# A change to a kernel

A Trainium2 kernel in raw Bass. Each change is traced through the code before it is run; then its result is given, and at the end why.

## The inputs

From the reference program:

~~~python
D_MODEL = 1024
BATCH = 1
SEQ = 1024
DEPTH = 1
DEC_BATCH = 1
DEC_SEQ = 64
PAST_LEN = 512
CHUNK = 64
CONV_W = 4
D_RNN = 1024
RG_BLOCKS = 8
RG_BW = D_RNN // RG_BLOCKS
RG_C = 8.0
D_ML = 2 * D_MODEL
H_ML = 8
DH_IN = D_ML // H_ML
DK = 128
DV = 256
D_FF = 4 * D_MODEL
EPS = 1e-6
IN_SIZES = (D_RNN, D_RNN, D_ML, D_ML, H_ML, H_ML, D_MODEL, D_MODEL)
D_IN_TOTAL = 2 * D_RNN + 2 * D_ML + 2 * H_ML + 2 * D_MODEL
kernel_name = 'hawk_mlstm_parallel_streaming_step'
~~~

The reference program's inputs, by name, type and shape:

~~~text
x_prompt: float32 [1, 1024, 1024]
x_sample: float32 [1, 64, 1024]
state_rglru_conv: float32 [1, 1, 3, 1024]
state_rglru_h: float32 [1, 1, 1024]
state_mlstm_conv: float32 [1, 1, 3, 2048]
state_mlstm_C: float32 [1, 1, 8, 256, 128]
state_mlstm_n: float32 [1, 1, 8, 128]
state_mlstm_m: float32 [1, 1, 8]
norm_mix: float32 [1, 1024]
w_in: float32 [1, 1024, 8208]
b_if: float32 [1, 16]
conv_rglru_w: float32 [1, 4, 1024]
conv_rglru_b: float32 [1, 1024]
rglru_wa: float32 [1, 8, 128, 128]
rglru_ba: float32 [1, 1024]
rglru_wx: float32 [1, 8, 128, 128]
rglru_bx: float32 [1, 1024]
rglru_lambda: float32 [1, 1024]
conv_mlstm_w: float32 [1, 4, 2048]
conv_mlstm_b: float32 [1, 2048]
mlstm_wq: float32 [1, 8, 256, 128]
mlstm_wk: float32 [1, 8, 256, 128]
mlstm_wv: float32 [1, 8, 256, 256]
w_branch_a: float32 [1, 1024, 1024]
w_branch_b: float32 [1, 2048, 1024]
w_out: float32 [1, 1024, 1024]
norm_mlp: float32 [1, 1024]
w_mlp_up: float32 [1, 1024, 4096]
w_mlp_down: float32 [1, 4096, 1024]
norm_final: float32 [1024]
~~~

## The kernel

This version passes the check below. Parts that the changes do not touch are left out, as marked.

~~~python
from contextlib import ExitStack
import numpy as np
import concourse.bass as bass
from concourse import mybir
F32 = mybir.dt.float32
F32R = mybir.dt.float32r
ACT = mybir.ActivationFunctionType
ALU = mybir.AluOpType
P = 128
D_MODEL = 1024
SEQ = 1024
DEC_SEQ = 64
# ... lines 13 to 50 left out
GROUPS = D_FF // D_MODEL
# ... lines 52 to 85 left out
UP_GROUPS = GROUPS
DOWN_GROUPS = GROUPS - 1
ALL_GROUPS = UP_GROUPS + DOWN_GROUPS
# ... lines 89 to 129 left out
XC, R, I, TH, G, SQ, H, GG = range(8)
# ... lines 131 to 138 left out
def build(nc, x_t, small_d, rowmask_d, w_d, c0_d, rows_d, mixa_d, y_d, conv_d, hlast_d, c_d, n_d, m_d):
# ... lines 140 to 154 left out
    acc = sb("acc", [P, KB, COLS])
# ... lines 156 to 330 left out
    def weights_at(group, r):
        if isinstance(group, int) and group < UP_GROUPS:
            first, second = W_MLP + 32 * group + 2 * r, W_MLP + 32 * group + 2 * (r + 4)
        else:
            first = 32 * group + (W_MLP - 32 * UP_GROUPS + 16 + 4 * r)
# ... lines 336 to 348 left out
    def hid_out(group, r):
        rows = 2 * r
        if isinstance(group, int) and group == UP_GROUPS - 1:
            return acc[:, rows, FIRST], acc[:, rows, SECOND], acc[:, rows + 1, FIRST], acc[:, rows + 1, SECOND]
        return [hid_q[r % 2][:, j, :] for j in range(4)]
    def hid_free(group, r):
        if isinstance(group, int) and group == UP_GROUPS - 1:
# ... lines 356 to 386 left out
    def _(sp):
# ... lines 388 to 476 left out
        with sp.Fori(1, UP_GROUPS - 1) as group:
# ... lines 478 to 487 left out
        for group in range(UP_GROUPS - 1, ALL_GROUPS):
# ... lines 489 to 510 left out
    def _(pool):
# ... lines 512 to 554 left out
        def unit(group, r, final=False):
# ... lines 556 to 588 left out
        for c in range(2 * KB):
# ... lines 590 to 592 left out
            elif c == 1:
                pool.wait_ge(s_mm, index(ALL_GROUPS - 1, 3, P7) + 1)
            elif c == 6:
                pool.wait_ge(s_mm, index(ALL_GROUPS - 1, 3, P3) + 1)
            elif c == 10:
                pool.wait_ge(s_mm, PRODUCTS)
            elif c == 14:
# ... lines 600 to 611 left out
    def _(pe):
        def weight_block(slot, k, last_k, chunk, ws, off, last, rhs_hi, rhs_lo, before=None, done=None):
# ... lines 614 to 624 left out
            elif k == last_k and done is not None:
                mm.then_inc(done, 1)
        def product(slot, blocks, rhs_hi, rhs_lo, before=None, done=None):
# ... lines 628 to 724 left out
        def head(h):
# ... lines 726 to 734 left out
            def scores(c):
# ... lines 736 to 738 left out
                elif c == 1:
# ... lines 740 to 841 left out
        def unit(group, r, ready, ready_next, final=False):
# ... lines 843 to 874 left out
        def group_of(group, first, following_first=None, final=False):
# ... lines 876 to 890 left out
        with pe.Fori(1, UP_GROUPS - 1) as group:
            group_of(group, None)
        group_of(UP_GROUPS - 1, None, by_pair(1))
        for group in range(UP_GROUPS, ALL_GROUPS):
            v = group - UP_GROUPS + 1
# ... lines 896 to 925 left out
    def _(act):
# ... lines 927 to 1136 left out
        def gate_on(n):
            if n < 2:
                act.wait_ge(s_dr[n], (A_GB, B_GB)[n] - 4)
            elif n in EARLY:
# ... lines 1141 to 1242 left out
        def store_last(r):
            u = 4 * (UP_GROUPS - 1) + r
            act.wait_ge(h_sq, 4 * u + 4)
            act.wait_ge(h_sqv, 2 * u + 2)
            rows = slice(2 * r, 2 * r + 2)
            act.dma_start(hid_d[r:KB:4].rearrange("b p c -> p b c"), acc[:, rows, :]).then_inc(h_st[r % 2], 16)
# ... lines 1249 to 1291 left out
                a(last_x[:, b, 0, :], last_x[:, b, 1, :].bitcast(F32), ACT.Copy, s_nhi)
        def free1(group, r):
            u = 4 * group + r
            if isinstance(group, int) and group > UP_GROUPS:
                act.wait_ge(h_add, ADDS * (u - 4 * UP_GROUPS - 4) + 2)
            else:
                act.wait_ge(s_q, QUARTERS * u + 3)
        def unit(group, r, between=None, final=False):
            u, n = 4 * group + r, following(group, r)
            between = between if between is not None else (lambda step: None)
            act.wait_ge(w_add, 4 * u + 2)
            w_form(group, r, P7, raw21)
            between(0)
            if not final:
                act.wait_ge(r_raw11, 16 * u + 32)
                w_form(group, r, P1, raw11)
            between(1)
            act.wait_ge(w_add, 4 * u + 4)
            w_form(group, r, P3, wsum[:])
            between(2)
            act.wait_ge(r_raw22[r % 2], 32 * group + (16 * (r // 2) + 16))
            w_form(group, r, P4, raw22s[r % 2])
            between(3)
            if not final:
                act.wait_ge(w_add, 4 * u + 5)
                w_form(*n, P5, wsum[:])
                between(4)
                act.wait_ge(s_mm, index(group, r, P1) + 1)
                free1(group, r)
                copy1(u + 1, bank(group, r, P1))
                act.wait_ge(w_add, 4 * u + 7)
                w_form(*n, P6, wsum[:])
                between(5)
                act.wait_ge(r_raw12, 16 * u + 32)
                w_form(*n, P2, raw12)
                between(6)
        act.wait_ge(w_add, 2)
        w_form(0, 0, P7, raw21)
        t3_hi()
        act.wait_ge(r_raw11, 32)
        w_form(0, 0, P1, raw11)
        b22_hi()
        act.wait_ge(w_add, 4)
        w_form(0, 0, P3, wsum[:])
        act.wait_ge(r_raw22[0], 16)
        w_form(0, 0, P4, raw22s[0])
        t4_hi()
        relu2(0, 0, 0)
        act.wait_ge(w_add, 5)
        w_form(0, 1, P5, wsum[:])
        relu2(0, 0, 1)
        act.wait_ge(s_mm, index(0, 0, P1) + 1)
        free1(0, 0)
        copy1(1, bank(0, 0, P1))
        act.wait_ge(w_add, 7)
        w_form(0, 1, P6, wsum[:])
        act.wait_ge(r_raw12, 32)
        w_form(0, 1, P2, raw12)
        def hid(group, r, prev, late_sums=(1, 2, 3)):
            def between(step):
                if step in late_sums[0:3]:
                    for i in range(3):
                        if late_sums[i] == step:
                            sum_hi(*prev, i)
                if step == 4:
                    relu2(group, r, 0)
                    relu2(group, r, 1)
                elif step == 5 and isinstance(group, int) and group == 0 and r in (1, 2):
                    norm_out(r)
                elif step == 6:
                    store(*prev)
            return between
        for r in range(1, 4):
            unit(0, r, hid(0, r, (0, r - 1), (3, 4, 4) if r == 1 else (1, 2, 3)))
        def up_group(group):
            for r in range(4):
                unit(group, r, hid(group, r, (group, r - 1) if r else (group - 1, 3)))
        with act.Fori(1, UP_GROUPS - 1) as group:
            up_group(group)
        def last_hid(group, r, step):
# ... lines 1372 to 1380 stand in the diff
        def operands(group, r, step):
            v = group - UP_GROUPS + 2
            if v <= DOWN_GROUPS:
                if (r, step) == (2, 5):
                    load_raw(v, 0)
                elif (r, step) == (3, 1):
                    raw_hi(v, 0)
                    act.wait_ge(s_mm, index(group, r, P5) + 1)
                    load_split(v, T1)
                elif (r, step) == (3, 2):
                    act.wait_ge(s_mm, index(group, r, P6) + 1)
                    load_split(v, T2)
                elif (r, step) == (3, 3):
                    act.wait_ge(s_mm, index(group, r, P2) + 1)
                    load_raw(v, 1)
                elif (r, step) == (3, 4):
                    act.wait_ge(s_mm, index(group, r, P7) + 1)
                    load_raw(v, 2)
                elif (r, step) == (3, 6):
                    raw_hi(v, 1)
                    act.wait_ge(s_mm, index(group, r, P3) + 1)
                    load_raw(v, 3)
            elif (r, step) == (2, 5):
                load_last(0)
            elif (r, step) == (3, 1):
                last_hi(0)
                act.wait_ge(s_mm, index(group, r, P5) + 1)
                load_last(1)
            elif (r, step) == (3, 2):
                act.wait_ge(s_mm, index(group, r, P6) + 1)
                load_last(2)
            elif (r, step) == (3, 3):
                last_hi(1)
                act.wait_ge(s_mm, index(group, r, P2) + 1)
                load_last(3)
                last_hi(2)
                last_hi(3)
            if (r, step) == (0, 0) and v > 1:
                raw_hi(v - 1, 2)
            if (r, step) == (0, 1) and v > 1:
                raw_hi(v - 1, 3)
                act.wait_ge(s_mm, index(group, r, P5))
                load_split(v - 1, T4)
        def late(group, r):
            def between(step):
                last_hid(group, r, step)
                operands(group, r, step)
            return between
        for group in range(UP_GROUPS - 1, ALL_GROUPS):
            for r in range(4):
                unit(group, r, late(group, r), final=(group, r) == (ALL_GROUPS - 1, 3))
        nc.scalar.activation(warm[:], eps_c[:], ACT.Sqrt).then_inc(s_warm, 1)
        def final(t, n):
            lo, hi = LAST_TILES[t]
            q = KB * t + n
            act.wait_ge(f_acc, q + 1)
            if q >= 2:
                act.wait_ge(s_ssum, 2 * KB - 1 + q - 1)
            a(sq[:, q % 2, 0:hi - lo], acc[:, n, lo:hi], ACT.Square, s_sq)
            act.wait_ge(s_sq, 2 * KB + q + 1)
            a(acc[:, n, lo:hi], acc[:, n, lo:hi], ACT.Copy, f_gain, scale=gain3(n))
        def last_std(t):
            lo, hi = LAST_TILES[t]
            act.wait_ge(s_norm, 3 + t + 1)
            nc.scalar.activation(rstd[:, lo:hi], ps[:, 6 + t % 2, 0:hi - lo], ACT.Sqrt, scale=1.0 / D_MODEL,
                                 bias=eps_c[:, 0:1]).then_inc(s_std, 1)
        for t in range(TILES):
            for n in range(KB):
                final(t, n)
                if t and n == 2:
                    last_std(t - 1)
        last_std(TILES - 1)
    @block.vector
    def _(dve):
        V = nc.vector
        def stt(out, in0, scalar, in1, op0, op1, inc):
            V.scalar_tensor_tensor(out, in0, scalar, in1, op0, op1).then_inc(inc, 1)
        def tt(out, in0, in1, op, inc):
            V.tensor_tensor(out, in0, in1, op).then_inc(inc, 1)
        dve.sem_inc(r_ylo, FREE)
# ... lines 1461 to 1502 left out
        for k, step in enumerate(steps[1:]):
            dve.wait_ge(s_spv, k + 1)
            step().then_inc(s_spv, 1)
# ... lines 1506 to 1656 left out
        def xm(h, chunk, drained, between=lambda step: None):
# ... lines 1658 to 1664 left out
            for cb in range(2):
                other = between if cb else (lambda step: None)
# ... lines 1667 to 1710 left out
        def head(h, last):
# ... lines 1712 to 1737 left out
            for c in range(NCH):
# ... lines 1739 to 1744 left out
                elif c < NCH - 1:
# ... lines 1746 to 1944 left out
        def up_unit(group, r, prev, extra=None):
            q = hid_out(group, r)
            extra = extra if extra is not None else (lambda step: None)
            hid21(*prev)
            last_sum(*prev)
            dve.wait_ge(s_q, QUARTERS * (4 * group + r))
            partials(group, r)
            sums_lo(*prev)
# ... lines 1953 to 1979 left out
        def recip(step):
            w = slice(step * COLS // 3, (step + 1) * COLS // 3)
# ... lines 1982 to 1989 left out
        with dve.Fori(1, UP_GROUPS - 1) as group:
# ... lines 1991 to 2001 left out
        def operands(group, r, step):
            v = group - UP_GROUPS + 2
            if v <= DOWN_GROUPS:
                f = {(3, 1): B11, (3, 4): B21, (3, 5): T3}.get((r, step))
                if f is not None:
                    raw_lo(v, f)
            else:
                i = {(3, 1): 0, (3, 2): 1, (3, 3): 2, (3, 4): 3}.get((r, step))
                if i is not None:
                    last_lo(i)
            if v > 1 and (r, step) == (0, 1):
                raw_lo(v - 1, B22)
        group = UP_GROUPS - 1
# ... lines 2015 to 2041 left out
        def mixed(u, part, half, n, count, done):
# ... lines 2043 to 2047 left out
            dve.wait_ge(h_add, ADDS * (u - 4 * UP_GROUPS - 4) + done)
        group = UP_GROUPS
# ... lines 2050 to 2067 left out
        for group in range(UP_GROUPS + 1, ALL_GROUPS):
# ... lines 2069 to 2120 left out
        for t in range(TILES):
            for n in range(KB):
# ... lines 2123 to 2127 left out
                elif t:
# ... lines 2129 to 2239 left out
~~~

## The check

Each version is built for the chip and then run in the instruction-level simulator with its race detector on. The run must end, and the outputs must be finite and agree with the reference within bounds. A version can fail by a data race, a semaphore race, a deadlock, NaN or inf, wrong values, a read of memory that it has not written, or a refusal by the build. The simulator fills memory that was never written with NaN and refuses most reads of bytes that still belong to an earlier tile.

## Change 1, to the kernel above

~~~diff
--- before.py
+++ after.py
@@ -1372,9 +1372,13 @@
             prev = (group, r - 1) if r else (group - 1, 3)
             if prev[0] < UP_GROUPS - 1:
                 hid(group, r, prev)(step)
-            elif prev[0] == UP_GROUPS - 1:
-                if step == 2:
+            elif prev[0] == UP_GROUPS - 1 or (group, r) == (UP_GROUPS, 1):
+                if step == 2 and prev[1] < 2:
                     store_last(prev[1])
+                elif (group, r, step) == (UP_GROUPS, 0, 5):
+                    store_last(2)
+                elif (group, r, step) == (UP_GROUPS, 1, 2):
+                    store_last(3)
                 elif step == 4 and group == UP_GROUPS - 1:
                     relu2(group, r, 0)
                     relu2(group, r, 1)
~~~

### Trace

1. Single hunk, in `last_hid` on the ACT queue.
- The branch condition gains `or (group, r) == (UP_GROUPS, 1)`.
- The step-2 store gains `and prev[1] < 2`.
- Two `elif`s are new: `store_last(2)` at (UP_GROUPS, 0, 5) and `store_last(3)` at (UP_GROUPS, 1, 2).
- Touched: `acc` rows 2r and 2r+1 (DMA read), `hid_d[r:KB:4]` (DMA write), `h_st[r % 2]` (+16).
- No tile, bank or shape changes.

2. Constants. `GROUPS = D_FF // D_MODEL` = 4, so UP_GROUPS = 4, DOWN_GROUPS = 3, ALL_GROUPS = 7. The late loop runs groups 3 to 6. Before the change, `store_last(prev[1])` at step 2 gave: (3,1) store 0, (3,2) store 1, (3,3) store 2, (4,0) store 3. Each r was stored once, and `h_st[0]` and `h_st[1]` each got two increments of 16.

3. New trips, with `prev = (group, r - 1) if r else (group - 1, 3)`.
- (3,0): prev = (2,3), so the `hid` branch is taken, unchanged.
- (3,1), step 2: prev = (3,0), 0 < 2, store 0.
- (3,2), step 2: prev = (3,1), store 1.
- (3,3), step 2: prev = (3,2), 2 < 2 is false, and the two new tuples do not match. No store.
- (4,0), step 2: prev = (3,3), no store. Step 5 matches the first new `elif`, so store 2.

4. (4,1), step 2. Is store 3 reached? prev = (4,0). The outer test is true by its new second half. The first inner test is then `step == 2 and prev[1] < 2` with prev[1] = 0, which is true. The code calls `store_last(prev[1])`, that is `store_last(0)`, and the later `elif (group, r, step) == (UP_GROUPS, 1, 2)` is dead. Final sequence: 0, 1, 2, 0. Store 3 is never issued.

5. Do steps 4 and 5 of the widened branch disturb anything else? `step == 4 and group == UP_GROUPS - 1` is false for group 4. Step 5 at (4,0) occurs because `unit` calls `between(5)` when not `final`, and `final` holds only for (6,3). Store 2 is therefore issued, after `free1(4,0)`. Its delay leaves rows 4 and 5 of `acc` to be protected by whichever `h_st[0]` wait guards their reuse; that wait is left out.

6. What does the repeated store 0 wait for? In `store_last(0)`, u = 4 * 3 + 0 = 12, so it waits `h_sq` ≥ 52 and `h_sqv` ≥ 26. Both were met before the first store 0. Neither wait concerns anything done in group 4. The DMA reads `acc[:, 0:2, :]` and writes `hid_d` rows 0 and 4 a second time.

7. Who else uses rows 0 and 1 of `acc` then? `hid_out` puts the hidden quarters of group 3 there, and the final phase uses `acc[:, n, lo:hi]` as the sum. `h_add` is counted from `ADDS * (u - 4 * UP_GROUPS - 4)`, zero at u = 20, so additions start with group 5. Group 4 must therefore overwrite the old hidden values with its first results, rows 0 and 1 from unit u = 16. Those writing lines are left out. At (4,1), step 2, the visible ACT `s_q` wait is `QUARTERS * 16 + 3` from `free1(4,0)`. The next, `QUARTERS * 17 + 3`, comes only after `between(4)` of (4,1). Neither shows a wait for all quarters of u = 16 before the duplicate reads. A write gated on the original store of r = 0 also cannot know of a later duplicate. The read therefore falls in the window where these rows are replaced, with no printed ordering.

8. Is the DRAM destination ordered? Both stores write the same `hid_d` rows from ACT, and no printed ACT wait on `h_st[0]` stands between them. The Trainium skill's DMA page says two DMAs on the same engine or queue are not ordered, and that only a completion semaphore orders them. An indirect order through hidden waits is possible, but the printed lines give none.

9. Counts. `h_st[0]` now gets 16 × 3 and `h_st[1]` 16 × 1 in this phase, against 2 and 2. A consumer waiting for store 3's total on `h_st[1]` would hang. A wait for store 2 on `h_st[0]` could be filled partly by the duplicate, since two in-flight DMAs share the semaphore. The waits are left out, so both remain consequences. `hid_d` rows 3 and 7 also lack their group-3 values.

10. Ranking. The wrong branch is certain: store 0 twice, store 3 never. First in time is the duplicate at (4,1), reading `acc` rows being overwritten and rewriting `hid_d` rows with no printed order. The missing `h_st[1]` increment should bite later, around rows 6 and 7 or the last operand's reload, as a hang. The forecast is failure by a data race, with deadlock as the close alternative.

Verdict before the run: it fails with a data race (chance of passing: 2 in 100).

### Result

The version failed with a data race.

~~~text
RaceCondition: Single-core race (core 0)
READ(acc) without proper synchronization with prior op WRITE(acc) which is DVE instruction #1287, but this READ is only synchronized with DVE instructions through #1286. The current op is SDMA packets on HWDGE queue of Activation (qActDynamicHW) engines 0,1,2,3,4,5,6,7,8,9,10,11,12,13,14,15 (#157 on engine 0).
Prior Instruction I-13487 : DVE TensorTensor wait:S[quarter_out]>=115 out=[dt.float32@acc_set+544:[[8736, 128], [1, 548]]] in=[dt.float32@ps_set+2048:[[4096, 128], [512, 2], [1, 274]], dt.float32@small_set:[[586, 128], [1, 548]]] op=AluOpType.add  update:S[quarter_out]++1
Current Instruction I-10859 : ACT DMACopy wait:S[hid_squared_dve]>=26 out=[dt.float32@hid_set:[[1092, 128], [559104, 2], [1, 1092]]] in=[dt.float32@acc_set:[[8736, 128], [1092, 2], [1, 1092]]] queue=qActDynamicHW mode=Copy oob_is_err=True cce_op=AluOpType.bypass single_packet=False ant_dge_precooked=True  update:S[hid_stored0]+=16
~~~

## Trying a fix

Step 4 found it: `store_last(prev[1])` at (4, 1) repeats store 0. The read's `hid_squared_dve` ≥ 26 and `hid_stored0` identify it; DVE #1287 rewrites `acc` at +544 beforehand. The first test needs `group == UP_GROUPS - 1`, which makes the store-3 arm reachable.

~~~diff
--- before.py
+++ after.py
@@ -1374,5 +1374,5 @@
                 hid(group, r, prev)(step)
             elif prev[0] == UP_GROUPS - 1 or (group, r) == (UP_GROUPS, 1):
-                if step == 2 and prev[1] < 2:
+                if step == 2 and group == UP_GROUPS - 1 and prev[1] < 2:
                     store_last(prev[1])
                 elif (group, r, step) == (UP_GROUPS, 0, 5):
~~~

Stores 0 and 1 stay in group 3, store 2 falls at (4, 0, 5), and (4, 1, 2) reaches store 3. Each `h_st` again gets two increments of 16. The failing run reached the read at (4, 1, 2), so ACT passes the earlier steps. The risk left is a hidden wait on `h_st` that relied on the earlier issue of stores 2 and 3, giving a semaphore race or a deadlock. A pass is more likely. Chance of passing: 76 in 100.

The patched version passed the check.

The run confirms that the narrowed arm removes the race, and no hidden `h_st` wait failed as the forecast had feared; the patched version was not run on a chip. The patch cures the fault and gives up nothing of the change: stores 2 and 3 stay at the later steps, with no order added. The printed lines show no second place to mend. The run does not show which left-out waits guard rows 4 to 7 of `acc`.

## Why change 1 failed

The first true arm of an `if`/`elif` chain wins, a rule of plain Python that decides which instructions are built. Before the change the outer test, `prev[0] == UP_GROUPS - 1`, kept (4, 1) out of this branch, so `store_last(prev[1])` saw only pieces of group 3.

A chip would be harmed: the failing code never stores the pieces of r = 3 from group 3, and the repeated DMA can copy new sums over the hidden values in `hid_d`.

The trace in hindsight. Step 4 decided it, and it holds.

The result settles step 7's doubt: a DVE write to row 0 of `acc` is unordered with the repeated read. Step 7 inferred the overwriting writes from the `h_add` count, as their lines are left out; the message shows one of them. The 115 in the message equals `QUARTERS * 16 + 3` if `QUARTERS` is 7, a value not printed.

Step 8's order between the two `hid_d` writes, and step 9's hang or early wait on `h_st`, rest on left-out lines, and no run tested them. The second fault, store 3 missing, is absent from the patched version, in which each of the four stores is issued once.

To carry over. When a branch condition is widened, evaluate the inner arms in order for each newly admitted case, and list the resulting calls to confirm that each is made as often as intended, here once per store.
